# A change to a kernel

A Trainium2 kernel in Tile. Each change is traced through the code before it is run; then its result is given, and at the end why.

## The inputs

From the reference program:

~~~python
D_MODEL = 1024
BATCH = 1
SEQ = 256
DEPTH = 2
N_MIXERS = 2
HEAD_DIM = 64
MEM_LEN = 256
MEM_HEADS = 4
MEM_WIDTH = MEM_HEADS * HEAD_DIM
MIX_WIDTH = D_MODEL - MEM_WIDTH
CONV_WIDTH = 31
MOBA_HEADS = MIX_WIDTH // HEAD_DIM
MOBA_BLOCK = 256
MOBA_TOPK = 3
Q_CHUNK = 64
N_GROUPS = 4
EXPERTS_PER_GROUP = 8
EXPERT_TOPK = 2
D_EXPERT = 512
LN_EPS = 1e-5
DEEPNORM_ALPHA = (2 * DEPTH) ** 0.25
DEEPNORM_BETA = (8 * DEPTH) ** -0.25
N_CONV_LAYERS = (DEPTH + 1) // 2
N_MOBA_LAYERS = DEPTH // 2
ROPE_THETA = 10000.0
NORM_EPS = 1e-6
Q_BLOCK = 128
BIG = 1e9
NSA_HEADS = 8
NSA_KV_GROUPS = 2
NSA_HEADS_PER_GROUP = NSA_HEADS // NSA_KV_GROUPS
CMP_BLOCK = 32
CMP_STRIDE = 16
CMP_HIDDEN = 256
SLC_BLOCK = 64
SLC_TOPK = 16
WINDOW = 512
NSA_WIDTH = NSA_HEADS * HEAD_DIM
NSA_KV_WIDTH = NSA_KV_GROUPS * HEAD_DIM
DIFF_HEADS = 4
DIFF_QK_WIDTH = DIFF_HEADS * 2 * HEAD_DIM
DIFF_V_DIM = 2 * HEAD_DIM
DIFF_WIDTH = DIFF_HEADS * DIFF_V_DIM
SGU_CHUNK = 128
SGU_GROUPS = 4
SGU_WIDTH = 512
def setup_inputs(seed=0):
    out = dict(first_inputs(seed))
    for name, value in second_inputs(seed + 1).items():
        if name != "x":
            out[name + "_2"] = value
    return out
def setup_inputs(seed=0):
    import zlib
    import numpy as np
    out = dict(_drawn_inputs(seed))
    spreads = {}
    factors = {'conv_ln_g': 5.135,
     'conv_ln_b': 3.993,
     'b_rg': 7.473,
     'b_re': 5.455,
     'cmp_pos_k_2': 34.195,
     'cmp_pos_v_2': 3.013,
     'diff_lk1_2': 5.392,
     'diff_lk2_2': 22.432,
     'sgu_norm_2': 7.36,
     'b_merge_2': 8.0,
     'diff_subln_2': 2.715}
    for name, (base, spread) in spreads.items():
        noise = np.random.default_rng([zlib.crc32(name.encode()), seed]).standard_normal(out[name].shape)
        drawn = base * np.exp(spread * noise) if base else spread * noise
        out[name] = __import__('jax').numpy.asarray(drawn.astype(out[name].dtype))
    for name, factor in factors.items():
        out[name] = (out[name] * factor).astype(out[name].dtype)
    return out
~~~

## The kernel

This version passes the check below. Parts that the changes do not touch are left out, as marked.

~~~python
import math
from contextlib import ExitStack
import numpy as np
import concourse.bass as bass
import concourse.tile as tile
from concourse import mybir
from concourse._compat import with_exitstack
F32 = mybir.dt.float32
F32R = mybir.dt.float32r
I32 = mybir.dt.int32
AF = mybir.ActivationFunctionType
OP = mybir.AluOpType
AX = mybir.AxisListType
P = 128
T = 256
D = 1024
KD = D // P
DEPTH = 2
ALPHA = (2 * DEPTH) ** 0.25
LN_EPS = 1e-5
NORM_EPS = 1e-6
SCALE = 64 ** -0.5
NEG = -1e30
NG, NE, FE = 4, 8, 512
CAP = 64
D_FF = 2816
N_CMP = 15
C_ID, C_UP, C_IOTA, C_RS, C_FREQ, C_N1 = 0, 128, 256, 384, 420, 421
C_TRI, C_ROT, C_M01, C_MNEG, C_HM, C_SEL, C_N = 421, 677, 805, 837, 869, 877, 907
def make_consts():
    c = np.zeros((P, C_N), np.float32)
    i = np.arange(P)
    c[:, C_ID:C_ID + P] = np.eye(P)
    for p in range(P):
        half = (p % 64) < 32
        c[p + 32 if half else p - 32, C_ROT + p] = -1.0 if half else 1.0
    c[:, C_UP:C_UP + P] = i[:, None] < i[None, :]
    c[:, C_TRI + P:C_TRI + 2 * P] = np.where(i[None, :] <= i[:, None], 0.0, NEG)
    c[:, C_IOTA:C_IOTA + P] = i[None, :]
    n = np.arange(16)
    for a in range(2):
        ok = (16 * n + 31)[None, :] <= (i + a * P)[:, None]
        ok[:, N_CMP:] = False
        c[:, C_M01 + 16 * a:C_M01 + 16 * a + 16] = ok
        c[:, C_MNEG + 16 * a:C_MNEG + 16 * a + 16] = np.where(ok, 0.0, NEG)
    c[:, C_HM:C_HM + 8] = (i // 16)[:, None] == np.arange(8)[None, :]
    c[:60, C_SEL:C_SEL + 30] = (np.arange(60) % 30)[:, None] == np.arange(30)[None, :]
    c[:72, C_RS:C_RS + 36] = (np.arange(72) % 36)[:, None] == np.arange(36)[None, :]
    freq = (10000.0 ** (-np.arange(32, dtype=np.float64) / 32)).astype(np.float32)
    c[:, C_FREQ] = freq[i % 32]
    return c
ROW = {"ln1_g": 0, "ln1_b": 8, "ln2_g": 16, "ln2_b": 24, "sgu_b": 32, "b_r": 36}
N_ROW = 38
V_DWB, V_LNG, V_LNB, V_BM, V_SUB, V_SN = 0, 6, 12, 18, 66, 68
N_V = 76
class Unit:
    def __init__(self, tiles, nk, n):
        self.tiles, self.nk, self.n, self.pieces, self.gate = tiles, nk, n, None, None
class Kern:
    def __init__(self, ctx, tc, a, out):
        self.ctx, self.tc, self.nc, self.a, self.out = ctx, tc, tc.nc, a, out
        self.dbg = {}
        ep = ctx.enter_context
        self.cp = ep(tc.tile_pool(name="cp", bufs=1))
        self.wp = ep(tc.tile_pool(name="wp", bufs=RAW_BUFS))
        self.hp = ep(tc.tile_pool(name="hp", bufs=HL_BUFS))
        self.pp = ep(tc.tile_pool(name="pp", bufs=4, space=bass.MemoryType.PSUM))
        self.n = 0
        self.cold = False
        self.nraw, self.rx = 0, None
        self.nhl, self.hx = 0, None
    def phase(self, es, name):
        self.sp = es.enter_context(self.tc.tile_pool(name="sp_" + name, bufs=2))
    def uid(self, s):
        self.n += 1
        return f"{s}_{self.n}"
    def ps(self, name="ps"):
        return self.pp.tile([P, 512], F32, tag="pd", name=self.uid(name))
    def pa(self, name="pa"):
        return self.pp.tile([P, 512], F32, tag="pa", name=self.uid(name))
    def small(self, shape, name="sm", dt=F32, tag=None, bufs=None):
        return self.sp.tile(shape, dt, tag=tag or name, name=self.uid(name), bufs=bufs)
    def dump(self, name, ap):
        if name in self.dbg:
            self.nc.sync.dma_start(self.dbg[name], ap)
    def raw(self):
        if self.cold:
            return self.rx.tile([P, RAW_SIZE], F32, tag="rawx", name=self.uid("raw"), bufs=RX_BUFS)
        self.nraw += 1
        if self.rx and self.nraw % (RAW_BUFS + RX_BUFS) >= RAW_BUFS:
            return self.rx.tile([P, RAW_SIZE], F32, tag="rawx", name=self.uid("raw"), bufs=RX_BUFS)
        return self.wp.tile([P, RAW_SIZE], F32, tag="raw", name=self.uid("raw"))
    def load_unit(self, srcs, nk, kd=None):
# ... lines 94 to 96 left out
        for k0 in range(0, nk, kt):
            k1 = min(nk, k0 + kt)
            t = self.raw()[:, :(k1 - k0) * n].rearrange("p (k n) -> p k n", n=n)
            step = kd or k1 - k0
# ... lines 101 to 108 left out
    def load_cols(self, w, cols, kd=None):
        wv = w.rearrange("(k p) n -> p k n", p=P)
        return self.load_unit([wv[:, :, c0:c1] for c0, c1 in cols], w.shape[0] // P, kd)
    def load_rows(self, w, nk, mapping="k p"):
        return self.load_unit([w.rearrange("(k p) n -> p k n" if mapping == "k p" else "(p k) n -> p k n", p=P)], nk)
    def split(self, unit, eng=None):
        if unit.pieces:
            return unit.pieces
        n = unit.n
        step = max(1, HL_SIZE // n)
        unit.pieces = res = []
        for b0, b1, t in unit.tiles:
            for k0 in range(b0, b1, step):
                k1 = min(b1, k0 + step)
                src = t[:, k0 - b0:k1 - b0, :]
                pool, bufs = self.hp, 1 if self.cold else None
                self.nhl += 1
                if self.hx and self.nhl % (HL_BUFS + HX_BUFS) >= HL_BUFS:
                    pool, bufs = self.hx, HX_BUFS
                hi = pool.tile([P, HL_SIZE], F32R, tag="hl", name=self.uid("whi"), bufs=bufs)
                hi = hi[:, :(k1 - k0) * n].rearrange("p (k n) -> p k n", n=n)
                lo = pool.tile([P, HL_SIZE], F32R, tag="lo", name=self.uid("wlo"), bufs=bufs)
                lo = lo[:, :(k1 - k0) * n].rearrange("p (k n) -> p k n", n=n)
                if unit.gate is None:
                    self.nc.scalar.activation(hi, src, AF.Copy)
                else:
                    self.nc.scalar.activation(hi, src, AF.Identity, scale=unit.gate)
# ... lines 136 to 138 left out
        return res
    def split_act(self, hi, lo, src, scale=None):
        if scale is None:
            self.nc.scalar.activation(hi, src, AF.Copy)
            self.nc.vector.tensor_tensor(lo, src, hi.bitcast(F32), op=OP.subtract)
        else:
            self.nc.scalar.activation(hi, src, AF.Identity, scale=scale)
            self.nc.vector.scalar_tensor_tensor(lo, src, scale, hi.bitcast(F32), OP.mult, OP.subtract)
    def mm(self, out, lhsT, rhs, start, stop):
        self.nc.tensor.matmul(out, lhsT, rhs, start=start, stop=stop)
    def fm(self, unit, xh, xl, banks, eng=None):
        nk, nc_ = unit.nk, unit.n // P
        for k0, k1, hi, lo in self.split(unit, eng):
            self.fm_part(k0, k1, hi, lo, nk, nc_, xh, xl, banks)
    def fm_part(self, k0, k1, hi, lo, nk, nc_, xh, xl, banks):
        for c in range(nc_):
            o = banks[c // 2][:, (c % 2) * T:(c % 2) * T + T]
            cs = slice(c * P, (c + 1) * P)
            for k in range(k0, k1):
                h, w = hi[:, k - k0, cs], lo[:, k - k0, cs]
                self.mm(o, h, xh[:, k, :], k == 0 and c % 2 == 0, False)
                self.mm(o, h, xl[:, k, :], False, False)
                self.mm(o, w, xh[:, k, :], False, k == nk - 1 and (c % 2 == 1 or c == nc_ - 1))
    def tmm(self, unit, xh, xl, outs, first=True, last=True, tt_outer=False, eng=None, last_first=False, tts=(0, 1)):
        pieces = list(self.split(unit, eng))
        if last_first:
            pieces = pieces[-1:] + pieces[:-1]
        k_first, k_last = pieces[0][0], pieces[-1][1] - 1
        def part(tt, k0, k1, hi, lo):
            ts = slice(tt * P, (tt + 1) * P)
            for k in range(k0, k1):
                st, en = first and k == k_first, last and k == k_last
                for o, cs in outs[tt]:
                    self.mm(o, xh[:, k, ts], hi[:, k - k0, cs], st, False)
                for o, cs in outs[tt]:
                    self.mm(o, xh[:, k, ts], lo[:, k - k0, cs], False, False)
                for o, cs in outs[tt]:
                    self.mm(o, xl[:, k, ts], hi[:, k - k0, cs], False, en)
# ... lines 177 to 184 left out
    def rsqrt_cols(self, out, a):
        V = self.nc.vector
        n = a.shape[1]
        h = self.small([P, n], f"rc_h{n}", bufs=3)
        t = self.small([P, n], f"rc_t{n}", bufs=3)
        V.tensor_scalar(out.bitcast(I32), a.bitcast(I32), -0.5, float(0x5F3759DF), OP.mult, OP.add)
        V.tensor_scalar(h, a, -0.5, None, OP.mult)
        for _ in range(3):
# ... lines 193 to 198 left out
    def rsqrt(self, v, n):
        nc = self.nc
        y = self.small([P, n], f"rs_y{n}", bufs=1 if n > 64 else 3)
        t = self.small([P, n], f"rs_t{n}", bufs=1 if n > 64 else 3)
        nc.vector.tensor_scalar(y.bitcast(I32), v.bitcast(I32), -0.5, float(0x5F3759DF), OP.mult, OP.add)
        for _ in range(3):
            nc.vector.scalar_tensor_tensor(t, v, -0.5, y, OP.mult, OP.mult)
            nc.vector.tensor_tensor(t, t, y, op=OP.mult)
            nc.vector.scalar_tensor_tensor(y, t, 1.5, y, OP.add, OP.mult)
        return y
    def row_bcast(self, out, r, stop=True):
        for c in range(0, out.shape[1], 256):
            o = out[:, c:min(c + 256, out.shape[1])]
            sel = self.ident[0:N_ROW, r:r + 1].to_broadcast([N_ROW, P])
            self.mm(o, sel, self.rows[:, 0:o.shape[1]], True, stop)
            r += 1
    def transpose(self, out, in_):
        k = in_.shape[0]
        self.nc.tensor.transpose(out, in_, self.ident[:k, :k])
    def setup(self):
        nc, a, cp = self.nc, self.a, self.cp
        self.c = cp.tile([P, C_N1], F32, name="consts")
        nc.scalar.dma_start(self.c[:, 0:P], a["consts"][:, 0:P])
        self.ident = self.c[:, C_ID:C_ID + P]
        self.ones = cp.tile([P, P], F32, name="ones")
        nc.gpsimd.memset(self.ones, 1.0)
        self.one = cp.tile([P, 1], F32, name="one")
        nc.gpsimd.memset(self.one, 1.0)
        self.mv2 = cp.tile([P, 2, 2], F32, name="mv2")
        self.rs2 = cp.tile([P, 2], F32, name="rs2")
    def load_vecs(self):
        nc, a, cp = self.nc, self.a, self.cp
        q = nc.gpsimd
        tmp = self.hp.tile([P, HL_SIZE], F32, tag="hl", name="vrows")
        self.vrows = v, dw, pv = tmp[:N_V, 768:896], tmp[:31, 0:768], tmp[:64, 896:1024]
        nc.scalar.dma_start(dw, a["conv_dw_w"][0])
        for r, n, src in ((V_DWB, 6, a["conv_dw_b"]), (V_LNG, 6, a["conv_ln_g"]), (V_LNB, 6, a["conv_ln_b"])):
            nc.scalar.dma_start(v[r:r + n, :], src.rearrange("o (r c) -> (o r) c", c=P))
        for r, n, src in ((V_BM, 48, a["b_merge_2"]),
                          (V_SUB, 2, a["diff_subln_2"]), (V_SN, 8, a["sgu_norm_2"])):
            q.dma_start(v[r:r + n, :], src.rearrange("o (r c) -> (o r) c", c=P))
        for i, nm in enumerate(("cmp_pos_k_2", "cmp_pos_v_2")):
            q.dma_start(pv[32 * i:32 * i + 32, :], a[nm].rearrange("l (c j) d -> (l c) (j d)", j=2))
        self.rows = cp.tile([N_ROW, 256], F32, name="rows")
        nc.gpsimd.memset(self.rows, 0.0)
        for nm in ("ln1_g", "ln1_b", "ln2_g", "ln2_b"):
            q.dma_start(self.rows[ROW[nm]:ROW[nm] + 8, :], a[nm].rearrange("l (c n) -> (l c) n", n=256))
# ... lines 246 to 250 left out
    def setup_conv_vecs(self):
        nc = self.nc
        v, dw, pv = self.vrows
        self.dw = self.hx.tile([P, 6, 31], F32, name="dw")
        self.cvec = self.hx.tile([P, 18], F32, name="cvec")
        t = self.ps("dps")
        for c in range(6):
            self.transpose(t[:, c * 32:c * 32 + 31], dw[:, c * P:(c + 1) * P])
        self.transpose(t[:, 192:210], v[:18, :])
        nc.vector.tensor_copy(self.dw, t[:, :192].rearrange("p (c j) -> p c j", j=32)[:, :, :31])
        nc.vector.tensor_copy(self.cvec, t[:, 192:210])
    def setup_vecs(self):
        nc, cp = self.nc, self.cp
        v, dw, pv = self.vrows
        self.vec = cp.tile([P, N_V], F32, name="vec")
        t = self.ps("vps")
        self.transpose(t[:, :N_V], v)
        self.transpose(t[:, 128:192], pv)
        nc.vector.tensor_copy(self.vec, t[:, :N_V])
        self.pos = cp.tile([P, 64], F32, name="cpos")
        nc.vector.tensor_copy(self.pos, t[:, 128:192])
    def transposed_split(self, x, pool, tag, bufs=None):
        xh = pool.tile([P, KD, T], F32R, tag=tag, bufs=bufs, name=self.uid("xTh"))
        xl = pool.tile([P, KD, T], F32R, tag=tag, bufs=bufs, name=self.uid("xTl"))
        for k2 in range(0, KD, 2):
            t = self.ps("xT")
            for k in (k2, k2 + 1):
                for tt in range(2):
                    o = (k - k2) * T + tt * P
                    src = x[tt] if isinstance(x, list) else x[:, tt]
                    self.transpose(t[:, o:o + P], src[:, k * P:(k + 1) * P])
            self.split_act(xh[:, k2:k2 + 2, :], xl[:, k2:k2 + 2, :], t.rearrange("p (k t) -> p k t", k=2))
        return xh, xl
    def ln_stats(self, x, mv, rstd):
        V = self.nc.vector
        for tt in range(2):
            st = self.small([P, 2, 6], "ln_st")
            for h in range(2):
                V.bn_stats(st[:, h, :], x[:, tt, h * 512:(h + 1) * 512])
            V.bn_aggr(mv[:, tt], st)
            var = self.small([P, 1], "ln_var")
            V.tensor_scalar(var, mv[:, tt, 1:2], LN_EPS, None, OP.add)
            self.rsqrt_cols(rstd[:, tt:tt + 1], var)
    def ln_rows(self, grow, brow):
        gb = [self.pa("lng"), self.pa("lng"), self.pa("lnb"), self.pa("lnb")]
        for h in range(2):
            self.row_bcast(gb[h], grow + 2 * h)
            self.row_bcast(gb[2 + h], brow + 2 * h)
        return gb
    def ln_apply(self, x, mv, rstd, gb, rows_first=False):
        V = self.nc.vector
        for t0, h0 in (((0, None), (1, None)) if rows_first else ((None, 0), (None, 1))):
            for i in range(2):
                tt, h = (t0, i) if h0 is None else (i, h0)
                s = slice(h * 512, (h + 1) * 512)
                V.scalar_tensor_tensor(x[:, tt, s], x[:, tt, s], mv[:, tt, 0:1], gb[h], OP.subtract, OP.mult)
            for i in range(2):
                tt, h = (t0, i) if h0 is None else (i, h0)
                s = slice(h * 512, (h + 1) * 512)
                V.scalar_tensor_tensor(x[:, tt, s], x[:, tt, s], rstd[:, tt:tt + 1], gb[2 + h], OP.mult, OP.add)
    def layernorm(self, x, grow, brow):
        gb = self.ln_rows(grow, brow)
        mv, rstd = self.small([P, 2, 2], "ln_mv"), self.small([P, 2], "ln_rstd")
        self.ln_stats(x, mv, rstd)
        self.ln_apply(x, mv, rstd, gb)
    def rms_rstd(self, x, tt, n):
        nc = self.nc
        ss = self.small([P, 2], "rms_ss", bufs=4)
        for h in range(2):
            m = n // 2
            junk = self.small([P, 512], "ropet", tag="t2", bufs=T2_BUFS)
            nc.scalar.activation(junk[:, :m], x[:, tt, h * m:(h + 1) * m], AF.Square, accum_out=ss[:, h:h + 1])
        v = self.small([P, 1], "rms_v", bufs=4)
        nc.vector.tensor_scalar(v, ss[:, 0:1], ss[:, 1:2], n * NORM_EPS, OP.add, OP.add)
        r = self.small([P, 1], "rms_r", bufs=4)
        self.rsqrt_cols(r, v)
        return r
    def softmax_rows(self, sc, mask, n):
        nc = self.nc
        e = self.small([P, T], "att_e", bufs=4)
# ... lines 331 to 341 left out
    def attention_pair(self, jobs, out, first, last, causal):
        nc = self.nc
        V = nc.vector
# ... lines 345 to 351 left out
        for j, sc in zip(jobs, scs):
# ... lines 353 to 365 left out
        for sc, es in zip(scs, ess):
# ... lines 367 to 385 left out
    def causal_mask(self, tt):
        return self.tri[:, P:2 * P] if tt == 0 else self.tri
    def memory_attention(self, qT, yh, yl):
        for c in range(2):
            jobs = []
            for hh in range(2):
                r = slice(hh * 64, hh * 64 + 64)
                h = 2 * c + hh
                jobs.append(dict(rows=r, q=qT[r, c, :], k=self.memK[r, c, :], gate=None,
                                 v=lambda kb, h=h: self.memV[:, kb, h * 64:(h + 1) * 64]))
            o = self.attention_pair(jobs, None, True, True, False)
            self.split_act(yh[:, 6 + c, :], yl[:, 6 + c, :], o[:, :T])
    def mem_kv(self, pool):
# ... lines 399 to 403 left out
        self.memK = self.fb.tile([P, 2, T], F32, name="memK")
        self.memV = self.fb.tile([P, 2, T], F32, name="memV")
        unit = self.load_cols(a["w_mem_kv"], [(0, 512)])
        tk = self.ps("mk")
        tv = self.ps("mv")
# ... lines 409 to 419 left out
    def out_proj(self, l, yh, yl, x):
        nc = self.nc
        for n2 in range(2):
            unit = self.load_cols(self.a["w_o"][l], [(n2 * 512, n2 * 512 + 512)])
            o = [self.ps("wo") for _ in range(2)]
            self.tmm(unit, yh, yl, [[(o[t], slice(0, 512))] for t in range(2)], tt_outer=n2 == 1, last_first=l == 0)
            for tt in range(2):
                s = x[:, tt, n2 * 512:(n2 + 1) * 512]
                nc.vector.scalar_tensor_tensor(s, s, ALPHA, o[tt], OP.mult, OP.add)
        self.layernorm(x, ROW["ln1_g"] + 4 * l, ROW["ln1_b"] + 4 * l)
    def mixer_conv(self, x):
        nc, a = self.nc, self.a
        with ExitStack() as es:
            self.phase(es, "conv")
            big = self.hx = es.enter_context(self.tc.tile_pool(name="mc", bufs=1))
            a8 = es.enter_context(self.tc.tile_pool(name="mc8", bufs=4))
            xh, xl = self.transposed_split(x, a8, "a8")
            hp = big.tile([P, 6, T + 30], F32, tag="hpad", name="hpad")
            nc.gpsimd.memset(hp[:, :, 0:30], 0.0)
            cv = big.tile([P, 6, T], F32, tag="cv", name="cv")
            w = a["conv_w_in"][0]
            qm = big.tile([P, 2, T], F32, tag="qm", name="qm0")
            ptmp = big.tile([P, T], F32, tag="ptmp", name="ptmp")
            self.setup_conv_vecs()
            onesc = big.tile([P, P], F32, name="onesc")
# ... lines 445 to 455 left out
            def pool_taps(out, c, j0):
                G = nc.gpsimd
                G.tensor_scalar(out, hp[:, c, j0:j0 + T], self.dw[:, c, j0:j0 + 1],
                                self.cvec[:, V_DWB + c:V_DWB + c + 1], OP.mult, OP.add)
                for j in range(j0 + 1, 31):
                    G.tensor_tensor(ptmp, hp[:, c, j:j + T], self.dw[:, c, j:j + 1].to_broadcast([P, T]), op=OP.mult)
                    G.tensor_tensor(out, out, ptmp, op=OP.add)
# ... lines 463 to 499 left out
            yh = a8.tile([P, KD, T], F32R, tag="a8", name="yh0")
            yl = a8.tile([P, KD, T], F32R, tag="a8", name="yl0")
# ... lines 502 to 506 left out
            sq = big.tile([P, 6, T], F32, tag="hpad", name="sq")
# ... lines 508 to 531 left out
    def expert_unit(self, l, e, which):
        g, j = divmod(e, NE)
        if which < 2:
            return self.load_rows(self.a["w_gate" if which == 0 else "w_up"][l, g, j], 8, "p k" if e or which else "k p")
        return self.load_rows(self.a["w_down"][l, g, j], 4, "p k")
    def route(self, l, x, r, m2):
        nc, a = self.nc, self.a
        V = nc.vector
        iota = self.c[:, C_IOTA:C_IOTA + P]
        ((_, _, wt),) = self.load_unit([a["w_rg"][l].rearrange("(k p) n -> p k n", p=P),
                                        a["w_re"][l].rearrange("(k p) n -> p k n", p=P)], KD).tiles
        wr = self.hp.tile([P, HL_SIZE], F32R, tag="hl", name=self.uid("wr"))[:, :KD * 72].rearrange("p (k n) -> p k n", k=KD)
# ... lines 544 to 549 left out
        lt = m2.tile([72, T], F32, name=self.uid("lgT"), tag="pgt")
# ... lines 551 to 556 left out
        L = lg[:, 0:72].rearrange("p (t n) -> p t n", t=2)
        gl, el = L[:, :, 0:4], L[:, :, 4:36]
        scratch = m2.tile([P, FE], F32, name=self.uid("scratch"), tag="up", bufs=1)
        used = [0]
        def st(shape, name):
            if name in ("key", "ccomb", "flag", "rg", "go") or len(shape) == 2:
                return r.tile(shape, F32, name=self.uid(name), tag=name)
            c0 = used[0]
            used[0] = c1 = c0 + math.prod(shape[1:])
            assert c1 <= FE
            t = scratch[:, c0:c1]
            if len(shape) == 3:
                return t.rearrange("p (a b) -> p a b", a=shape[1])
            return t.rearrange("p (a b c) -> p a b c", a=shape[1], b=shape[2]) if len(shape) == 4 else t
        def first_max(v, n, name):
            m = st([P, 2], name + "m")
            V.tensor_reduce(m, v, AX.X, OP.max)
            eq = st([P, 2, n], name + "e")
            mb = m.unsqueeze(2).to_broadcast([P, 2, n])
            V.tensor_tensor(eq, v, mb, op=OP.is_ge)
            V.tensor_tensor(eq, eq, ioff[:, :, :n], op=OP.mult)
            i = st([P, 2], name + "i")
            V.tensor_reduce(i, eq, AX.X, OP.min)
            oh = st([P, 2, n], name + "o")
            V.tensor_tensor(oh, ioff[:, :, :n], i.unsqueeze(2).to_broadcast([P, 2, n]), op=OP.is_equal)
            return m, oh
# ... lines 583 to 586 left out
        V.tensor_tensor(ge, gl, gm.unsqueeze(2).to_broadcast([P, 2, 4]), op=OP.subtract)
# ... lines 588 to 602 left out
        V.tensor_tensor(d, m2, m1, op=OP.subtract)
# ... lines 604 to 607 left out
        V.tensor_tensor(w1, w1, gw, op=OP.mult)
        w2 = st([P, 2], "w2")
        V.tensor_tensor(w2, w1, d, op=OP.mult)
        wi = st([P, 2, 8], "wi")
        wj = st([P, 2, 8], "wj")
        V.tensor_tensor(wi, o1, w1.unsqueeze(2).to_broadcast([P, 2, 8]), op=OP.mult)
        V.tensor_tensor(wj, o2, w2.unsqueeze(2).to_broadcast([P, 2, 8]), op=OP.mult)
        V.tensor_tensor(wi, wi, wj, op=OP.add)
        V.tensor_tensor(wj, o1, o2, op=OP.add)
# ... lines 617 to 642 left out
        val = r.tile([P, 2, 32, 4], F32R, name=self.uid("val"), tag="val")
# ... lines 644 to 657 left out
        ni = r.tile([P, 1], I32, name=self.uid("ni"), tag="ni")
        V.tensor_copy(ni, ncold)
        ccomb = st([P, 2, 32], "ccomb")
        V.tensor_tensor(ccomb, comb, cold, op=OP.mult)
        self.dump("key", key)
        return dict(key=key, rg=rg, oh=oh, val=val, ccomb=ccomb, flag=flag, ni=ni, xT=(xTh, xTl))
    def moe(self, l, x, following):
        nc, a = self.nc, self.a
        with ExitStack() as es:
            self.phase(es, f"moe{l}")
            mp = es.enter_context(self.tc.tile_pool(name=f"moe_{l}", bufs=1))
            xh = mp.tile([P, 2, KD, P], F32R, tag="xh", name=self.uid("xh"))
            xl = mp.tile([P, 2, KD, P], F32R, tag="xl", name=self.uid("xl"))
            with self.tc.tile_pool(name=f"moe2_{l}", bufs=2) as m2:
                R = self.route(l, x, mp, m2)
# ... lines 673 to 681 left out
            with self.tc.tile_pool(name=f"cold_{l}", bufs=2) as m2:
# ... lines 683 to 692 left out
    def hot_experts(self, l, x, xh, xl, R, m2):
        nc = self.nc
        V = nc.vector
        iota = self.c[:, C_IOTA:C_IOTA + P]
        NX = NG * NE
        st = [dict() for _ in range(NX)]
        grp = [dict() for _ in range(NG)]
        def gather(e0):
            g = e0 // NE
            pd = m2.tile([P, 2, 2, 2, CAP], F32R, tag="pd", name=self.uid("pd"), bufs=1)
# ... lines 703 to 706 left out
            xg = m2.tile([P, KD, 2, P], F32R, tag="xg", name=self.uid("xg"))
# ... lines 708 to 719 left out
            gs = m2.tile([P, 2, 4], F32, tag="gs", name=self.uid("gs"), bufs=3)
            V.tensor_copy(gs, gv[:, :8].rearrange("p (e n) -> p e n", n=4))
            cs = m2.tile([P, 2], F32, tag="cs", name=self.uid("cs"), bufs=3)
# ... lines 723 to 725 left out
            if e0 % NE == 0:
                pg = m2.tile([P, 2, P], F32, tag="pg", name=self.uid("pg"), bufs=1)
# ... lines 728 to 730 left out
                pgt = m2.tile([P, 2, P], F32, tag="pgt", name=self.uid("pgt"), bufs=2)
# ... lines 732 to 736 left out
        def product(e, i):
            t = self.ps("gu")
            for k0, k1, hi, lo in self.split(self.expert_unit(l, e, i), {(0, 1): (nc.gpsimd, nc.gpsimd, nc.gpsimd, nc.gpsimd), (1, 0): (nc.gpsimd, nc.gpsimd, None, nc.gpsimd)}.get((e, i))):
                for k in range(k0, k1):
                    self.mm(t, st[e]["xg"][:, k, :], hi[:, k - k0, :], k == 0, False)
                    self.mm(t, st[e]["xg"][:, k, :], lo[:, k - k0, :], False, k == KD - 1)
            s = m2.tile([P, FE], F32, tag="up" if i else f"gate{e % 2}", name=self.uid("gus"), bufs=1)
            nc.scalar.activation(s, t, AF.Copy)
            st[e][i] = s
        def hidden(e):
            gu = []
            for i in range(2):
# ... lines 749 to 755 left out
                S = m2.tile([P, P], F32, tag=f"S{i}", name=self.uid("S"))
# ... lines 757 to 764 left out
            hh, hl = (m2.tile([P, FE], F32R, tag=t, name=self.uid(t), bufs=1) for t in ("hh", "hlo"))
            sg = m2.tile([P, FE], F32, tag=f"gate{e % 2}", name=self.uid("sg"), bufs=1)
# ... lines 767 to 770 left out
        def down(e):
# ... lines 772 to 789 left out
            for h in range(2):
                fs = m2.tile([P, 512], F32, tag="hlo" if h else "hh", name=self.uid("fs"), bufs=1)
# ... lines 792 to 794 left out
                    t = self.ps("sc")
                    self.mm(t, g["pgt"][:, tt], fs, True, True)
                    V.tensor_tensor(x[:, tt, s], x[:, tt, s], t, op=OP.add)
        def dense_gate():
            o = [self.pa("dgu") for _ in range(2)]
            self.tmm(self.expert_unit(l, 0, 0), *R["xT"], [[(o[t], slice(0, FE))] for t in range(2)], eng=nc.gpsimd)
            st[0][0] = []
            for tt in range(2):
                s = m2.tile([P, FE], F32, tag=f"gate{tt}", name=self.uid("dgs"), bufs=1)
                nc.scalar.activation(s, o[tt], AF.Copy)
                st[0][0].append(s)
# ... lines 806 to 818 left out
    def cold_experts(self, l, x, xh, xl, R, m2, stats):
        nc, a, tc = self.nc, self.a, self.tc
        V = nc.vector
# ... lines 822 to 824 left out
        with tc.For_i(0, n):
            oh = m2.tile([P, 32], F32, tag="coh", name=self.uid("coh"))
            io = m2.tile([P, 32], F32, tag="cio", name=self.uid("cio"))
            ei = m2.tile([P, 1], F32, tag="cei", name=self.uid("cei"))
            V.tensor_scalar(io, iota, -64.0, None, OP.add)
            V.tensor_tensor(oh, io, flag, op=OP.mult)
            V.tensor_reduce(ei, oh, AX.X, OP.min)
            V.tensor_scalar(oh, io, ei, None, OP.is_equal)
            V.tensor_tensor(flag, flag, oh, op=OP.subtract)
            eint = m2.tile([P, 1], I32, tag="cint", name=self.uid("cint"))
            V.tensor_scalar(eint, ei, 64.0, None, OP.add)
            cw = m2.tile([P, 2], F32, tag="ccw", name=self.uid("ccw"))
            cx = m2.tile([P, 2, 32], F32, tag="ccx", name=self.uid("ccx"))
# ... lines 838 to 842 left out
            for xx in (xh, xl):
                t8 = m2.tile([P, KD, T], F32R, tag="xg", name=self.uid("cxT"))
                for k2 in range(0, KD, 2):
                    t = self.ps("cxT")
                    for k in (k2, k2 + 1):
                        for tt in range(2):
                            o = (k - k2) * T + tt * P
                            self.transpose(t[:, o:o + P], xx[:, tt, k, :].bitcast(F32))
                    nc.scalar.activation(t8[:, k2:k2 + 2, :], t.rearrange("p (k t) -> p k t", k=2), AF.Copy)
                xt.append(t8)
            sg = [m2.tile([P, FE], F32, tag="sg", name=self.uid("csg")) for _ in range(2)]
# ... lines 854 to 862 left out
            hs = m2.tile([P, 2, 4, T], F32R, tag="xg", name=self.uid("chs"))
# ... lines 864 to 880 left out
    def mixer_moba(self, x):
        nc, a = self.nc, self.a
        with ExitStack() as es:
            self.phase(es, "moba")
            big = self.hx = es.enter_context(self.tc.tile_pool(name="mb", bufs=1))
            b2 = es.enter_context(self.tc.tile_pool(name="mb2", bufs=2))
            self.tri = big.tile([P, 2 * P], F32, name="tri")
            nc.gpsimd.dma_start(self.tri, a["consts"][:, C_TRI:C_TRI + 2 * P])
            xh, xl = self.transposed_split(x, b2, "xT")
            yh = big.tile([P, KD, T], F32R, name="yh1")
            yl = big.tile([P, KD, T], F32R, name="yl1")
            w = a["moba_w_in"][0]
            v = big.tile([P, 2, 768], F32, name="mv")
            qm = big.tile([P, 2, T], F32, name="qm1")
            qk = []
            for u in range(3):
                unit = self.next.pop(0) if u == 0 else self.load_cols(w, [(u * 256, u * 256 + 256), (768 + u * 256, 1024 + u * 256)])
                b = [self.ps("q"), self.ps("k")]
                self.fm(unit, xh, xl, b, nc.gpsimd if u == 0 else None)
                q = b2.tile([P, 2, T], F32, tag="q", name=self.uid("q"))
                kt = b2.tile([P, 2, T], F32, tag="k", name=self.uid("k"))
                nc.scalar.activation(q, b[0].rearrange("p (c t) -> p c t", c=2), AF.Copy)
                nc.vector.tensor_copy(kt, b[1].rearrange("p (c t) -> p c t", c=2))
                if u == 0:
# ... lines 905 to 907 left out
                    for t in range(2):
                        nc.scalar.activation(v[:, t, 0:512], b[t], AF.Copy)
                if u == 1:
                    self.setup_lambda()
                    unit = self.load_cols(w, [(2304, 2560), (2048, 2304)])
                    b = [self.ps("qm"), self.ps("v")]
                    self.fm_tm(unit, xh, xl, b[0], b[1])
                    nc.scalar.activation(qm, b[0].rearrange("p (c t) -> p c t", c=2), AF.Copy)
                    nc.vector.tensor_copy(v[:, :, 512:768], b[1].rearrange("p (c t) -> p c t", c=2))
                for i in range(2):
                    c = 2 * u + i
                    jobs = []
                    for hh in range(2):
                        r = slice(hh * 64, hh * 64 + 64)
                        h = 2 * c + hh
                        jobs.append(dict(rows=r, q=q[r, i, :], k=kt[r, i, :], gate=None,
                                         v=lambda kb, h=h: v[:, kb, h * 64:(h + 1) * 64]))
                    o = self.attention_pair(jobs, None, True, True, True)
                    self.split_act(yh[:, c, :], yl[:, c, :], o[:, :T])
            self.memory_attention(qm, yh, yl)
            self.out_proj(1, yh, yl, x)
    def fm_tm(self, unit, xh, xl, bf, bt):
        for k0, k1, hi, lo in self.split(unit):
            self.fm_part(k0, k1, hi, lo, KD, 2, xh, xl, [bf])
            for tt in range(2):
                ts = slice(tt * P, (tt + 1) * P)
                o = bt[:, tt * T:(tt + 1) * T]
                for k in range(k0, k1):
                    self.mm(o, xh[:, k, ts], hi[:, k - k0, 256:512], k == 0 and tt == 0, False)
                    self.mm(o, xh[:, k, ts], lo[:, k - k0, 256:512], False, False)
                    self.mm(o, xl[:, k, ts], hi[:, k - k0, 256:512], False, k == KD - 1 and tt == 1)
    def setup_rope(self, pool):
        nc = self.nc
        V = nc.vector
        t1, t2 = (self.small([P, 512], "angles", tag="t2", bufs=T2_BUFS) for _ in range(2))
        pi = t1[0:1, 0:T].bitcast(I32)
        nc.gpsimd.dma_start(pi, self.a["positions_2"])
        pf = t1[0:1, T:2 * T]
        V.tensor_copy(pf, pi)
        pb = self.ps("posb")
        self.mm(pb[:, :T], self.ones[0:1, :], pf, True, True)
        ang, kq = t2[:, 0:T], t2[:, T:2 * T]
        V.tensor_scalar(ang, pb[:, :T], self.c[:, C_FREQ:C_FREQ + 1], None, OP.mult)
        magic = 12582912.0
        V.tensor_scalar(kq, ang, 1.0 / (2 * math.pi), magic, OP.mult, OP.add)
        V.tensor_scalar(kq, kq, magic, None, OP.subtract)
        c1 = 6.28125
        c2 = float(np.float32(round((2 * math.pi - c1) * 2 ** 20) / 2 ** 20))
        c3 = 2 * math.pi - c1 - c2
        for cc in (c1, c2, c3):
            V.scalar_tensor_tensor(ang, kq, -cc, ang, OP.mult, OP.add)
        pim = 3.1415925
        V.tensor_scalar(ang, ang, pim, -pim, OP.min, OP.max)
        self.cos = pool.tile([P, T], F32, name="cos")
        self.sin = pool.tile([P, T], F32, name="sin")
        nc.scalar.activation(self.sin, ang, AF.Sin)
        V.tensor_scalar(kq, ang, -1.0, None, OP.mult)
        V.tensor_tensor(ang, ang, kq, op=OP.max)
        V.tensor_scalar(ang, ang, -1.0, math.pi / 2, OP.mult, OP.add)
        nc.scalar.activation(self.cos, ang, AF.Sin)
    def setup_lambda(self):
        nc, cp = self.nc, self.cp
        V = nc.vector
        with self.tc.tile_pool(name="rope", bufs=1) as rp:
            lq = rp.tile([64, 2, 4], F32, name="lq")
            for i, nm in enumerate(("diff_lq1_2", "diff_lq2_2", "diff_lk1_2", "diff_lk2_2")):
                nc.gpsimd.dma_start(lq[:, :, i], self.a[nm].rearrange("l d -> d l"))
            pr = rp.tile([64, 2, 2], F32, name="lpr")
            V.tensor_tensor(pr, lq[:, :, 0:2], lq[:, :, 2:4], op=OP.mult)
            t = self.ps("lam")
            self.mm(t[:, 0:4], self.ones[0:64, :], pr, True, True)
            le = rp.tile([P, 2, 2], F32, name="le")
            nc.scalar.activation(le, t[:, 0:4].rearrange("p (l i) -> p l i", l=2), AF.Exp)
            self.lam = cp.tile([P, 2], F32, name="lam")
            V.tensor_tensor(self.lam, le[:, :, 0], le[:, :, 1], op=OP.subtract)
            self.sub = cp.tile([P, 2], F32, name="sub")
            for l in range(2):
                li = 0.8 - 0.6 * math.exp(-0.3 * l)
                V.tensor_scalar(self.lam[:, l:l + 1], self.lam[:, l:l + 1], li, None, OP.add)
                V.tensor_scalar(self.sub[:, l:l + 1], self.vec[:, V_SUB + l:V_SUB + l + 1], 1.0 - li, None, OP.mult)
            self.bmh = cp.tile([P, 48], F32, name="bmh")
            V.tensor_scalar(self.bmh, self.vec[:, V_BM:V_BM + 48], 0.5, None, OP.mult)
    def rope(self, dst, bank):
        nc = self.nc
        self.rope_sb(dst, bank)
    def rope_sb(self, dst, raw):
        V = self.nc.vector
        rot = self.pa("rot")
        hi, lo = (self.small([P, 512], "ropein", F32R, tag="t2", bufs=T2_BUFS) for _ in range(2))
        self.split_act(hi, lo, raw)
        self.mm(rot, self.rot, hi, True, False)
        self.mm(rot, self.rot, lo, False, True)
        tmp = self.small([P, 512], "ropet", tag="t2", bufs=T2_BUFS)
        b = [P, 2, T]
        V.tensor_tensor(tmp.rearrange("p (c t) -> p c t", c=2), rot.rearrange("p (c t) -> p c t", c=2),
                        self.sin.unsqueeze(1).to_broadcast(b), op=OP.mult)
        V.tensor_tensor(dst, raw.rearrange("p (c t) -> p c t", c=2), self.cos.unsqueeze(1).to_broadcast(b), op=OP.mult)
        V.tensor_tensor(dst, dst, tmp.rearrange("p (c t) -> p c t", c=2), op=OP.add)
    def normed_transposed(self, x, g, pool):
        nc = self.nc
        gs = []
        for h in range(2):
            gs.append(self.small([P, 512], "rms_g", tag="t2", bufs=T2_BUFS))
            nc.sync.dma_start(gs[h], g[h * 512:h * 512 + 512].partition_broadcast(P))
        xs = pool.tile([P, 2, D], F32, tag="mixed", name=self.uid("xs"))
        hh = pool.tile([P, KD, T], F32R, tag="hTh", name=self.uid("hTh"))
        hl = pool.tile([P, KD, T], F32R, tag="hTl", name=self.uid("hTl"))
        def steps():
            for tt in range(2):
                r = self.rms_rstd(x, tt, D)
                nc.vector.tensor_scalar(r, r, math.sqrt(D), None, OP.mult)
                ts = slice(tt * P, (tt + 1) * P)
                for h in range(2):
# ... lines 1021 to 1030 left out
    def compress_blocks(self, l, i, bank, pool):
        nc, a = self.nc, self.a
        V = nc.vector
        B = self.small([P, 16, 2, N_CMP], "cB", tag="t2", bufs=T2_BUFS)
        for g in range(2):
            src = bank[g * 64:(g + 1) * 64, i * T:(i + 1) * T].rearrange("p (m c j) -> p j c m", c=8, j=2)
            for j in range(2):
                r = slice(j * 64, j * 64 + 64)
                for c1 in range(2):
                    pc = 32 * i + 16 * l + 8 * c1
                    V.tensor_tensor(B[r, 8 * c1:8 * c1 + 8, g, :], src[:, j, :, c1:c1 + N_CMP],
                                    self.pos[r, pc:pc + 8].unsqueeze(2).to_broadcast([64, 8, N_CMP]), op=OP.add)
        n = 2 * N_CMP
        Bs = pool.tile([P, 16, 2 * n], F32R, tag="a4", name=self.uid("cBs"))
# ... lines 1045 to 1064 left out
    def block2_layer(self, l, x):
        nc, a, tc = self.nc, self.a, self.tc
        V = nc.vector
        w = a["w_in_2"][l]
        with ExitStack() as es:
            self.phase(es, f"b2_{l}")
            s1 = self.hx = es.enter_context(tc.tile_pool(name=f"s1_{l}", bufs=1))
            s4 = es.enter_context(tc.tile_pool(name=f"s4_{l}", bufs=A4_BUFS))
            def a4(shape, name, dt=F32):
                return s4.tile(shape, dt, tag="a4", name=self.uid(name))
            hh, hl, norm = self.normed_transposed(x, a["attn_norm_2"][l], s1)
            mixed = s1.tile([P, KD, T], F32, tag="mixed", name=self.uid("mixed"))
# ... lines 1077 to 1151 left out
            kd = s1.tile([P, 2, 2, T], F32, tag="kd", name=self.uid("kd"))
# ... lines 1153 to 1164 left out
            w2 = s1.tile([P, 2, 2, 64], F32, tag="w2k", name=self.uid("w2k"))
# ... lines 1166 to 1171 left out
            kbd = s1.tile([P, 2, 2, 16], F32, tag="kbd", name=self.uid("kbd"))
# ... lines 1173 to 1179 left out
            vsw = s1.tile([P, 2, 256], F32, tag="vsw", name=self.uid("vsw"))
            gt = s1.tile([P, 24, 2], F32, tag="gt", name=self.uid("gt"))
# ... lines 1182 to 1191 left out
            w2v = s1.tile([P, 2, 64], F32, tag="w2v", name=self.uid("w2v"))
# ... lines 1193 to 1196 left out
            vc = s1.tile([P, 64], F32, tag="vc", name=self.uid("vc"))
            V.tensor_copy(vc, t[:, 0:64])
            vbd = s1.tile([P, 8, 64], F32, tag="vbd", name=self.uid("vbd"))
# ... lines 1200 to 1230 left out
            pcT = s1.tile([P, T], F32, tag="pcT", name=self.uid("pcT"))
# ... lines 1232 to 1310 left out
            mh = s1.tile([P, KD, T], F32R, tag="hTh", name=self.uid("mh"))
            ml = s1.tile([P, KD, T], F32R, tag="hTl", name=self.uid("ml"))
# ... lines 1313 to 1346 left out
            def ffn1(u):
                f0, f1 = f0s[u]
                b1 = [self.ps("f1") for _ in range((f1 - f0) // 256)]
                self.fm(self.load_cols(a["w_ffn1_2"][l], [(f0, f1)]), hh, hl, b1, nc.gpsimd if u < 2 else None)
                gates[u] = a4([P, 4, T], "fsg")
                for i, b in enumerate(b1):
                    nc.scalar.activation(gates[u][:, 2 * i:2 * i + 2, :], b.rearrange("p (c t) -> p c t", c=2), AF.Silu)
            def ffn3(u):
                f0, f1 = f0s[u]
                b3 = [self.ps("f3") for _ in range((f1 - f0) // 256)]
                self.fm(self.load_cols(a["w_ffn3_2"][l], [(f0, f1)]), hh, hl, b3)
                fh, fl = prods[u] = a4([P, 4, T], "fh", F32R), a4([P, 4, T], "fl", F32R)
                for i, b in enumerate(b3):
                    s = gates[u][:, 2 * i:2 * i + 2, :]
                    V.tensor_tensor(s, s, b.rearrange("p (c t) -> p c t", c=2), op=OP.mult)
                    self.split_act(fh[:, 2 * i:2 * i + 2, :], fl[:, 2 * i:2 * i + 2, :], s)
            def ffn2(u):
                f0, f1 = f0s[u]
                self.tmm(self.load_rows(a["w_ffn2_2"][l, f0:f1, :], (f1 - f0) // P), *prods[u],
                         [[(acc[t][h], slice(h * 512, h * 512 + 512)) for h in range(2)] for t in range(2)],
                         first=u == 0, last=u == nu - 1, tt_outer=u == nu - 1)
# ... lines 1368 to 1379 left out
    def finish(self, x, pool):
        nc = self.nc
        h = pool.tile([P, 2, D], F32, tag="mixed", name="fin")
# ... lines 1383 to 1393 left out
RAW_BUFS, RX_BUFS, RAW_SIZE = 12, 11, 1024
CONV_PE, CONV_POOL = (2, 4), (0,)
CONV_TAPS = {4: 16}
HL_SIZE, HL_BUFS, HX_BUFS = 1024, 6, 1
A4_BUFS = 7
T2_BUFS = 5
@with_exitstack
def tile_kernel(ctx: ExitStack, tc: tile.TileContext, *args, upto=99):
# ... lines 1402 to 1406 left out
    def stop():
        nc.sync.dma_start(out[0].rearrange("(t p) d -> p t d", p=P), x)
    xp = ctx.enter_context(tc.tile_pool(name="xp", bufs=1))
    k.setup()
    x = xp.tile([P, 2, D], F32, name="x")
# ... lines 1412 to 1417 left out
    k.fb = fbs.enter_context(tc.tile_pool(name="fb", bufs=1))
# ... lines 1419 to 1429 left out
    k.b2 = ctx.enter_context(tc.tile_pool(name="b2", bufs=1))
    k.c2 = k.b2.tile([P, C_N - C_N1], F32, name="consts2")
    nc.sync.dma_start(k.c2, a["consts"][:, C_N1:])
    k.tri = k.c2[:, 0:2 * P]
    k.rot = k.b2.tile([P, P], F32R, name="rot")
# ... lines 1435 to 1438 left out
_INS = ['x', 'mem', 'w_mem_kv', 'conv_w_in', 'conv_dw_w', 'conv_dw_b', 'conv_ln_g', 'conv_ln_b', 'moba_w_in', 'w_o',
# ... lines 1440 to 1444 left out
_OUTS = [((1, 256, 1024), 'float32')]
def kernel(**inputs):
# ... lines 1447 to 1453 left out
    for name in _INS + ["consts"]:
        a = make_consts() if name == "consts" else _np.ascontiguousarray(inputs[name])
        arrays[f"in_{name}_dram"] = a
        args.append(nc.dram_tensor(f"in_{name}_dram", a.shape, _mybir.dt.from_np(a.dtype), kind="ExternalInput").ap())
    for i, (shape, dtype) in enumerate(_OUTS):
        dt = _mybir.dt.from_np(_np.dtype(dtype))
        args.append(nc.dram_tensor(f"out_{i}_dram", shape, dt, kind="ExternalOutput").ap())
# ... lines 1461 to 1466 left out
~~~

## The check

Each version is built for the chip and then run in the instruction-level simulator with its race detector on. The run must end, and the outputs must be finite and agree with the reference within bounds. A version can fail by a data race, a semaphore race, a deadlock, NaN or inf, wrong values, a read of memory that it has not written, or a refusal by the build. The simulator fills memory that was never written with NaN and refuses most reads of bytes that still belong to an earlier tile. Tile gives a tile its slot at its first write; tiles of one tag take their slots in the order in which the code first writes them, while other ready work may be reordered; a deadlock over slots is found when the kernel is built. The race detector takes semaphore waits and drains, with what follows from them, as order. Queue order serves between TensorE's matmuls and transposes, except in the row-tile case below; on another engine it does not order a compute instruction's write after an earlier compute instruction's read, whatever the distance. It also counts as data races, when nothing orders them, two engines on one PSUM bank and 32-partition quadrant, reads included; two matmuls from different row tiles of one tiling mode into one bank and quadrant; and two Pool instructions in which different Q7 cores both read or both write the same 16 partitions, the cores being counted from each operand's start partition. A wait on an engine's compute instruction covers its earlier compute instructions. Most reads of SBUF or PSUM bytes last written under another tensor's name are refused, padding included.

## Change 1, to the kernel above

~~~diff
--- before.py
+++ after.py
@@ -26,7 +26,7 @@
 D_FF = 2816
 N_CMP = 15
 C_ID, C_UP, C_IOTA, C_RS, C_FREQ, C_N1 = 0, 128, 256, 384, 420, 421
-C_TRI, C_ROT, C_M01, C_MNEG, C_HM, C_SEL, C_N = 421, 677, 805, 837, 869, 877, 907
+C_TRI, C_ROT, C_M01, C_MNEG, C_HM, C_SEL, C_M32, C_N = 421, 677, 805, 837, 869, 877, 907, 1035
 def make_consts():
     c = np.zeros((P, C_N), np.float32)
     i = np.arange(P)
@@ -48,6 +48,7 @@
     c[:72, C_RS:C_RS + 36] = (np.arange(72) % 36)[:, None] == np.arange(36)[None, :]
     freq = (10000.0 ** (-np.arange(32, dtype=np.float64) / 32)).astype(np.float32)
     c[:, C_FREQ] = freq[i % 32]
+    c[:, C_M32:C_M32 + P] = (i % 32)[:, None] == (i % 32)[None, :]
     return c
 ROW = {"ln1_g": 0, "ln1_b": 8, "ln2_g": 16, "ln2_b": 24, "sgu_b": 32, "b_r": 36}
 N_ROW = 38
@@ -220,8 +221,9 @@
         self.c = cp.tile([P, C_N1], F32, name="consts")
         nc.scalar.dma_start(self.c[:, 0:P], a["consts"][:, 0:P])
         self.ident = self.c[:, C_ID:C_ID + P]
-        self.ones = cp.tile([P, P], F32, name="ones")
-        nc.gpsimd.memset(self.ones, 1.0)
+        ones = cp.tile([P, 1], F32, name="ones")
+        nc.gpsimd.memset(ones, 1.0)
+        self.ones = ones.to_broadcast([P, P])
         self.one = cp.tile([P, 1], F32, name="one")
         nc.gpsimd.memset(self.one, 1.0)
         self.mv2 = cp.tile([P, 2, 2], F32, name="mv2")
@@ -908,6 +910,7 @@
                     for t in range(2):
                         nc.scalar.activation(v[:, t, 0:512], b[t], AF.Copy)
                 if u == 1:
+                    self.setup_angles()
                     self.setup_lambda()
                     unit = self.load_cols(w, [(2304, 2560), (2048, 2304)])
                     b = [self.ps("qm"), self.ps("v")]
@@ -936,35 +939,44 @@
                     self.mm(o, xh[:, k, ts], hi[:, k - k0, 256:512], k == 0 and tt == 0, False)
                     self.mm(o, xh[:, k, ts], lo[:, k - k0, 256:512], False, False)
                     self.mm(o, xl[:, k, ts], hi[:, k - k0, 256:512], False, k == KD - 1 and tt == 1)
-    def setup_rope(self, pool):
+    def setup_angles(self):
         nc = self.nc
         V = nc.vector
-        t1, t2 = (self.small([P, 512], "angles", tag="t2", bufs=T2_BUFS) for _ in range(2))
-        pi = t1[0:1, 0:T].bitcast(I32)
-        nc.gpsimd.dma_start(pi, self.a["positions_2"])
-        pf = t1[0:1, T:2 * T]
-        V.tensor_copy(pf, pi)
-        pb = self.ps("posb")
-        self.mm(pb[:, :T], self.ones[0:1, :], pf, True, True)
-        ang, kq = t2[:, 0:T], t2[:, T:2 * T]
-        V.tensor_scalar(ang, pb[:, :T], self.c[:, C_FREQ:C_FREQ + 1], None, OP.mult)
-        magic = 12582912.0
-        V.tensor_scalar(kq, ang, 1.0 / (2 * math.pi), magic, OP.mult, OP.add)
-        V.tensor_scalar(kq, kq, magic, None, OP.subtract)
-        c1 = 6.28125
-        c2 = float(np.float32(round((2 * math.pi - c1) * 2 ** 20) / 2 ** 20))
-        c3 = 2 * math.pi - c1 - c2
-        for cc in (c1, c2, c3):
-            V.scalar_tensor_tensor(ang, kq, -cc, ang, OP.mult, OP.add)
-        pim = 3.1415925
-        V.tensor_scalar(ang, ang, pim, -pim, OP.min, OP.max)
-        self.cos = pool.tile([P, T], F32, name="cos")
-        self.sin = pool.tile([P, T], F32, name="sin")
-        nc.scalar.activation(self.sin, ang, AF.Sin)
-        V.tensor_scalar(kq, ang, -1.0, None, OP.mult)
-        V.tensor_tensor(ang, ang, kq, op=OP.max)
-        V.tensor_scalar(ang, ang, -1.0, math.pi / 2, OP.mult, OP.add)
-        nc.scalar.activation(self.cos, ang, AF.Sin)
+        n = T // 4
+        self.sincos = self.cp.tile([P, 2, n], F32, name="sincos")
+        with self.tc.tile_pool(name="rope", bufs=1) as rp:
+            pi = rp.tile([P, n], I32, name="posi")
+            for b in range(4):
+                src = self.a["positions_2"][0, n * b:n * b + n]
+                nc.gpsimd.dma_start(pi[32 * b:32 * b + 32, :], src.partition_broadcast(32))
+            ang = rp.tile([P, n], F32, name="ang")
+            kq = rp.tile([P, n], F32, name="kq")
+            V.tensor_copy(kq, pi)
+            V.tensor_scalar(ang, kq, self.c[:, C_FREQ:C_FREQ + 1], None, OP.mult)
+            magic = 12582912.0
+            V.tensor_scalar(kq, ang, 1.0 / (2 * math.pi), magic, OP.mult, OP.add)
+            V.tensor_scalar(kq, kq, magic, None, OP.subtract)
+            c1 = 6.28125
+            c2 = float(np.float32(round((2 * math.pi - c1) * 2 ** 20) / 2 ** 20))
+            c3 = 2 * math.pi - c1 - c2
+            for cc in (c1, c2, c3):
+                V.scalar_tensor_tensor(ang, kq, -cc, ang, OP.mult, OP.add)
+            pim = 3.1415925
+            V.tensor_scalar(ang, ang, pim, -pim, OP.min, OP.max)
+            nc.scalar.activation(self.sincos[:, 0], ang, AF.Sin)
+            V.tensor_scalar(kq, ang, -1.0, None, OP.mult)
+            V.tensor_tensor(ang, ang, kq, op=OP.max)
+            V.tensor_scalar(ang, ang, -1.0, math.pi / 2, OP.mult, OP.add)
+            nc.scalar.activation(self.sincos[:, 1], ang, AF.Sin)
+    def setup_rope(self, pool):
+        t = self.ps("rope")
+        tv = t.rearrange("p (s b n) -> p s b n", s=2, b=4)
+        for b in range(4):
+            r = slice(32 * b, 32 * b + 32)
+            self.mm(tv[:, :, b, :], self.c2[r, C_M32 - C_N1:C_M32 - C_N1 + P], self.sincos[r], True, True)
+        sc = pool.tile([P, 512], F32, name="sc")
+        self.nc.scalar.activation(sc, t, AF.Copy)
+        self.sin, self.cos = sc[:, 0:T], sc[:, T:2 * T]
     def setup_lambda(self):
         nc, cp = self.nc, self.cp
         V = nc.vector
~~~

### Trace

1. The diff, hunk by hunk.
- Constants: `C_M32 = 907`, `C_N` 907 to 1035; `consts2` in pool `b2` widens from 486 to 614 columns.
- `make_consts`: a 128×128 mask, `p % 32 == m % 32`, at columns 907:1035.
- `setup`: `ones` shrinks from [P, P] to [P, 1]; `self.ones` becomes a step-0 broadcast view.
- `mixer_moba`: `setup_angles()` called at `u == 1`, before `setup_lambda()`.
- `setup_angles`: new tile `sincos` [P, 2, 64] in `cp`; pool "rope" with `posi`, `ang`, `kq`; four GpSimd DMAs; two `Sin` activations.
- `setup_rope`: one PSUM tile (tag "pd"), four matmuls with operands on partitions 32b:32b+32, one ScalarE copy into `sc` [P, 512].

2. Constants. `C_M32 - C_N1 = 907 - 421 = 486`; the slice 486:614 ends exactly at `C_N - C_N1 = 614`. `nc.sync.dma_start(k.c2, a["consts"][:, C_N1:])` writes all 614 columns under the name `consts2`, and `self.c2` is `k.c2`. `C_SEL` fills 877:907, so the mask overlaps nothing. The call of `setup_rope` is left out; the lines do not show where it stands relative to the `k.c2` allocation.

3. Space. `b2` grows 128×4 = 512 B per partition. `cp` loses 508 B on `ones` (less padding) and gains 2×64×4 = 512 B for `sincos`. `sc` is 2048 B, the same as `cos` plus `sin` at 1024 B each. Pool "rope" holds 3×256 B while the moba pools are open. The total cannot be formed from the printed lines; growth is under 1 KiB at either point.

4. Is the broadcast `ones` written and legal? `nc.gpsimd.memset(ones, 1.0)` writes column 0 on 128 partitions, and the view reads only that column. The printed reader is `self.mm(t[:, 0:4], self.ones[0:64, :], pr, True, True)`: stationary operand [64, 128] with free step 0. The Trainium skill ("TensorE: Matmul & The Clock Gate") gives fast weight load a column-step range of -1,023 to 1,024 elements, which contains 0, and it is off for fp32 anyway; `row_bcast` builds `sel` in the same form. The product sums `pr` over 64 partitions as before. Other readers of `self.ones` may lie in route, attention_pair, mixer_conv or block2_layer, whose lines are left out.

5. Loads in `setup_angles`, n = 64. Trip b=0: partitions 0:32 get positions 0:64. b=2: partitions 64:96 get 128:192. b=3: partitions 96:128 get 192:256. The four destinations are disjoint and cover `posi`; source and destination are both int32, and only the source repeats. `V.tensor_copy(kq, pi)` reads all 128 partitions after four tracked writes and converts to fp32, exact for positions under 2^24.

6. Who writes `self.c[:, C_FREQ:C_FREQ + 1]` before the moved read? `setup` loads columns 0:128 only; the load of 128:421 is left out. `route` reads `self.c[:, C_IOTA:...]` in moe 0, ahead of `mixer_moba`, which indicates that the rest of `consts` is loaded early, though the printed lines do not show column 420 itself. Value: partition p holds `freq[p % 32]`, so `ang[32b+j, n] = pos[64b+n]·freq[j]`.

7. The VectorE chain is the old chain on [P, 64]. All two-input operands start at partition 0. The write-after-read on `ang` (ScalarE `Sin` into `sincos[:, 0]`, then `V.tensor_tensor(ang, ang, kq, op=OP.max)`) and the rewrite of `kq` are tile accesses for which Tile emits waits. Both halves of `sincos` are written before the pool closes. The removed block took with it only two "t2" tiles and the "posb" PSUM tile, with their slot waits. A second pool named "rope" opens in `setup_lambda` directly after this one closes; the Trainium skill does not say whether a repeated pool name matters.

8. Values in `setup_rope`. `tv` is p, s (step 256), b (step 64), n (step 1). Trip b=0 writes columns 0:64 and 256:320; b=1 writes 64:128 and 320:384; b=3 writes 192:256 and 448:512. All 512 columns are covered. `out[m] = Σ_k mask[32b+k, m]·sincos[32b+k]` picks k = m % 32, giving sin or cos of `pos[64b+n]·freq[m % 32]` at column s·256 + 64b + n. That matches `self.sin = sc[:, 0:T]` and `self.cos = sc[:, T:2 * T]`. Each matmul is `True, True`: a start clears written-bits over the bank but keeps data, and nothing accumulates afterwards, so earlier columns survive.

9. Row tiles. Each matmul has K = 32, with `self.c2[r, ...]` and `self.sincos[r]` starting at partition 0, 32, 64, 96. The same skill page states that the row of the tile position is where the two operands start in SBUF, at 0/32/64/96, and that such matmuls in distinct row groups run concurrently, starting a few ns apart. So the four are row tiles (0,0), (32,0), (64,0), (96,0) of one tiling mode, K=32 and M=128. All starts are legal positions and both operands agree.

10. Where do they write? `t = self.ps("rope")` is a single [P, 512] fp32 tile: 2048 B per partition, one bank. With M = 128 every matmul writes all four quadrants of that bank. Does anything order b=0 against b=1? Both wait on the same inputs, `consts2` and `sincos`, and on the release of the "pd" slot, all met before b=0 starts. The column ranges are disjoint, no instruction of another engine sits between them, and the code adds no dependency; Tile gives two TensorE writes into one tile queue order only. The Trainium skill ("PSUM — Partial Sum Buffer") states that different row tiles cannot use one bank at the same time, that software has to synchronise them, and that such writes into one bank and quadrant raise a collision. The check denies queue order across row tiles and counts this very pair as a data race. No line closes it: pairs (0,1), (1,2), (2,3) all stand unordered on every schedule.

11. Remaining places. `self.nc.scalar.activation(sc, t, AF.Copy)` reads the bank after a tracked wait on the matmuls, fp32 to fp32, ScalarE from PSUM being legal. `rope_sb` reads `self.sin.unsqueeze(1)` as [P, 256] slices of `sc`, written whole by that copy. The "pd" tile has one reader and is released, so the slot count is as with "posb". The two `Sin` calls among the attention work cost table loads only.

12. Weighing. Indices, shapes and values hold (steps 2, 5, 8). A build refusal over space, the repeated pool name or an unseen use of the broadcast `ones` would come earlier, but none is shown by the printed lines. The fault of step 10 is certain whenever the run reaches `setup_rope`. The forecast is a data race: the four row-tile matmuls into the one "rope" PSUM bank.

Verdict before the run: it fails with a data race (chance of passing: 7 in 100).

### Result

The version failed with a data race.

~~~text
PsumBankConflict: PSUM bank conflict (core 0): PE WRITE(rope_4144_16046) and the earlier PE WRITE(rope_4144_16046) both use PSUM bank 3, partitions 0-31, and nothing orders them: the earlier instruction is PE instruction #6876 and engine PE is only synchronized with PE instructions through #6851. PSUM collision: two Tensor Engine matmuls from different row tiles (stationary operands at SBUF partitions 0 and 32, tiling mode 32x128) write the same PSUM bank quadrant (partitions 0-127 and 0-127) without ordering. The PE array runs different row tiles of one tiling mode concurrently; on trn2 this is NRT error 1004 (PSUM_COLLISION) at 4 or more fp32 columns per matmul and silently wrong sums at 1-2 columns.
Prior Instruction I-16047 :  PE Matmult wait:S[DMAHW0_49]>=1824 out=[dt.float32@rope_4144_16046_set:[[512, 128], [256, 2], [1, 64]]] in=[dt.float32@sincos_8461_set:[[128, 32], [1, 128]], dt.float32@consts2_15888_set+486:[[614, 32], [1, 128]]] start_tensor_calc=True stop_tensor_calc=True tile_size=(32, 128) tile_position=(0, 0) 
Current Instruction I-16048 :  PE Matmult out=[dt.float32@rope_4144_16046_set+64:[[512, 128], [256, 2], [1, 64]]] in=[dt.float32@sincos_8461_set+4096:[[128, 32], [1, 128]], dt.float32@consts2_15888_set+20134:[[614, 32], [1, 128]]] start_tensor_calc=True stop_tensor_calc=True tile_size=(32, 128) tile_position=(32, 0) 
~~~

## Trying a fix

Step 10 found it: I-16047 at tile position (0, 0) and I-16048 at (32, 0) are trips b=0 and b=1 into `rope_4144_16046`, PSUM bank 3. PE instruction #6876 is unordered, since PE is synchronized only through #6851. The spread must use one row tile in that bank.

~~~diff
--- before.py
+++ after.py
@@ -971,9 +971,11 @@
     def setup_rope(self, pool):
         t = self.ps("rope")
-        tv = t.rearrange("p (s b n) -> p s b n", s=2, b=4)
+        sc = pool.tile([P, 512], F32, name="sc")
+        self.nc.gpsimd.memset(sc, 0.0)
+        sv = sc.rearrange("p (s b n) -> p s b n", s=2, b=4)
         for b in range(4):
             r = slice(32 * b, 32 * b + 32)
-            self.mm(tv[:, :, b, :], self.c2[r, C_M32 - C_N1:C_M32 - C_N1 + P], self.sincos[r], True, True)
-        sc = pool.tile([P, 512], F32, name="sc")
+            self.nc.vector.tensor_copy(sv[r, :, b, :], self.sincos[r])
+        self.mm(t, self.c2[:, C_M32 - C_N1:C_M32 - C_N1 + P], sc, True, True)
         self.nc.scalar.activation(sc, t, AF.Copy)
         self.sin, self.cos = sc[:, 0:T], sc[:, T:2 * T]
~~~

One K=128 matmul replaces four row tiles, so the bank has a single PE writer. In `sc`, row 32b+k is zero outside block b; the mask therefore adds one value and zeros. Tile orders memset, copies, matmul and the overwriting activation. No SBUF or PSUM tile is added, and the matmul has 512 columns. Remaining risk: a later fault that the stopped run hid, such as an unseen use of broadcast `ones`. A pass is likely. Chance of passing: 88 in 100.

The patched version passed the check.

The run confirms that with one 128-row matmul nothing unordered remains in the bank, and that the values hold; it was not run on a chip. The patch cures the fault and keeps the change. It replaces the four row-tile matmuls by one and adds a memset and four VectorE copies. "must use one row tile in that bank" is too strong: four tiles in separate PSUM banks would also separate the writes.

## Why change 1 failed

The rule, in the Trainium skill ("PSUM — Partial Sum Buffer"): different row tiles of one tiling mode may not write one bank and quadrant without synchronisation, and queue order does not serve. A chip would meet the fault: 128 fp32 columns per matmul is above the 4 at which error 1004 is raised. Before the change `setup_rope` put a single matmul, from partition 0, into its "posb" tile, so no second row tile existed.

The trace in hindsight. The forecast was right. Steps 9 and 10 decided it, and they hold. Step 7 overstates with "only": the removed block also allocated `cos` and `sin`, which step 3 counts as replaced by `sc`. Steps 2, 4 and 6 rested on left-out lines (the call of `setup_rope`, other readers of `self.ones`, the load of column 420), and step 3 formed no total. The build accepted space, the repeated pool name "rope" and the broadcast `ones`. The patched version keeps all three, with `consts2` still at 614 columns, and passes, so they hold in the simulator; on a chip they are not run.

To carry over. When a change slices matmul operands at different 32-partition starts (K under 128), check which PSUM bank and quadrants each output uses: disjoint columns of one PSUM tile do not separate row tiles of one tiling mode, and queue order does not order them.
